# Hybrid gated-delta, gated-MLP and short-convolution block with feed-forward and gated projection

A Trainium2 kernel in Tile, and a series of changes to it. Each change is traced through the code, then its result is given.

The kernel normalises 512 tokens, runs three mixers (a spatial gating unit, eight gated-delta heads and a short convolution), and then a feed-forward and a gated projection. Most large products split fp32 operands into a high and a low part and add three matmuls in PSUM; the feed-forward uses a seven-product block scheme whose `w_ff2` weight sums are built by DMA copies and accumulating DMAs into `qd`. Python generators, stepped by `tick`, `count` and explicit `next` calls, interleave this side work with the matmul loops. Pool `r1` has one slot for tag `XH` and one for tag `XL`, reused in turn by mixer inputs, feed-forward inputs, the scratch `uscr` (tag `XH` alone) and the gate inputs. Tile derives the semaphores and slot hand-overs from the traced accesses, and `keep_in_program_order` fixes the order of selected DMAs.

## The inputs

The reference program's inputs, by name, type and shape:

~~~text
x: float32 [1, 512, 2048]
p: float32 [1, 1, 512, 256]
norm_mix: float32 [1, 2048]
w_in: float32 [1, 2048, 6672]
sg_ln_g: float32 [1, 512]
sg_ln_b: float32 [1, 512]
sg_w: float32 [1, 4, 128, 128]
sg_b: float32 [1, 4, 128]
sc_conv: float32 [1, 3, 512]
gdn_conv: float32 [1, 4, 3072]
gdn_a_log: float32 [1, 8]
gdn_dt_bias: float32 [1, 8]
gdn_norm: float32 [1, 128]
out_norm_a: float32 [1, 512]
out_norm_b: float32 [1, 512]
w_o: float32 [1, 2048, 2048]
norm_ffn: float32 [1, 2048]
w_ff1: float32 [1, 2048, 8192]
w_ff2: float32 [1, 8192, 2048]
norm_ple: float32 [1, 2048]
w_ple_gate: float32 [1, 2048, 2048]
w_ple_proj: float32 [1, 256, 2048]
norm_final: float32 [2048]
~~~

## The kernel

This version passes the check below. Parts that the changes do not touch are left out, as marked.

~~~python
from contextlib import ExitStack
import numpy as np
import concourse.bass as bass
import concourse.tile as tile
from concourse import mybir
from concourse.masks import make_identity
from concourse._compat import with_exitstack
F32 = mybir.dt.float32
F32R = mybir.dt.float32r
BF16 = mybir.dt.bfloat16
U8 = mybir.dt.uint8
AF = mybir.ActivationFunctionType
ALU = mybir.AluOpType
AX = mybir.AxisListType
PSUM = bass.MemoryType.PSUM
P = 128
S = 512
NT = S // P
D = 2048
KD = D // P
DFF = 8192
H = 8
EPS = 1e-6
SG0, SC0, QKV0, Z0, AB0 = 0, 1024, 2560, 5632, 6656
NLEV = 7
WAIT = 20
Y = (13, 1, 3, 3, 10, 6, 1, 3, 3, 2, 2, 4, 12)
BASE = 16
PUMP = 3
XC = (1024, 2048, 2048, 2048)
RING = 2816
# ... lines 32 to 34 left out
HS = S // 2
PAIRS = range(KD // 2)
XSLOT = (0, 6, 5, 4, 1, 3, 2)
NXR = 8
AHEAD1 = 200
NG = DFF // 256
NST = NG // 2
FW = D // 2
def block_levels():
    i = np.arange(P)[:, None]
    j = np.arange(P)[None, :]
    low = np.zeros((P, P), np.float32)
    for l in range(NLEV):
        b = 1 << l
        low[((i // (2 * b)) == (j // (2 * b))) & ((i & b) != 0) & ((j & b) == 0)] = l + 1
    return low
@with_exitstack
def hybrid_block(ctx: ExitStack, tc: tile.TileContext, x, p, norm_mix, w_in, sg_ln_g, sg_ln_b, sg_w,
# ... lines 53 to 61 left out
    const = ctx.enter_context(tc.tile_pool(name="const", bufs=1))
    dram = ctx.enter_context(tc.tile_pool(name="dram", bufs=1, space=bass.MemoryType.DRAM))
    r1 = ctx.enter_context(tc.tile_pool(name="r1", bufs=1))
    r2 = ctx.enter_context(tc.tile_pool(name="r2", bufs=2))
    wst = ctx.enter_context(tc.tile_pool(name="wst", bufs=1))
    ring = [wst.tile([P, RING], dt, name=nm) for nm, dt in (("wraw", F32), ("wh", F32R), ("wl", F32R))]
    spot = [0]
    small = ctx.enter_context(tc.tile_pool(name="small", bufs=2))
    gsp = tc.tile_pool(name="gs", bufs=1, side="right")
    gs = gsp.__enter__()
    sgctx = ExitStack()
    uvp = sgctx.enter_context(tc.tile_pool(name="uvp", bufs=1))
    uvg = uvp.tile([P, NT, 1024], F32, name="uvg")
    xctx = ExitStack()
    xp = xctx.enter_context(tc.tile_pool(name="xp", bufs=1))
    xt = [xp.tile([P, D], F32, name=f"x{tt}") for tt in range(NT)]
    gm = xp.tile([P, D], F32, name="gm")
    junk = xp.tile([P, D], BF16, name="junk")
    rh, rl = (r2.tile([P, KD, 256], F32R, name="r2") for _ in range(2))
# ... lines 81 to 92 left out
    ident = const.tile([P, P], F32, name="ident")
    make_identity(nc, ident)
    ones = gs.tile([P, P], F32, name="ones")
    nc.vector.memset(ones, 1.0)
    triu = gs.tile([P, P], F32, name="triu")
    strict = gs.tile([P, P], F32, name="strict")
# ... lines 99 to 102 left out
    eps = const.tile([P, 1], F32, name="eps")
    nc.vector.memset(eps, EPS)
    warm = const.tile([P, 1], F32, name="warm")
    nc.scalar.activation(warm, eps, AF.Square)
    mhalf = const.tile([P, 32], F32, name="mhalf")
    nc.vector.memset(mhalf, -0.5)
    lev = gs.tile([P, NLEV - 5, P], U8, name="lev")
    levf = gs.tile([P, P], F32, name="levf")
# ... lines 111 to 113 left out
    rows = gs.tile([P, P], F32, name="rows")
# ... lines 115 to 126 left out
    rows2 = gs.tile([2 * KD, P], F32, name="rows2")
    for i, src in enumerate((norm_ffn, norm_ple)):
        nc.sync.dma_start(rows2[i * KD:(i + 1) * KD], src.rearrange("o (g q) -> (o g) q", q=P))
    alog = gs.tile([P, H], F32, name="alog")
    nc.sync.dma_start(alog, gdn_a_log.broadcast_to([P, H]))
    dtb = gs.tile([P, H], F32, name="dtb")
    nc.sync.dma_start(dtb, gdn_dt_bias.broadcast_to([P, H]))
    def rstd(dst, ssq, n, count):
        ms = small.tile([P, n], F32, name="rs_ms")
        nc.vector.tensor_scalar(ms, ssq, 1.0 / count, EPS, ALU.mult, ALU.add)
        nc.gpsimd.tensor_tensor(dst, ms, mhalf[:, :n], ALU.pow)
    def bc(ap, n):
        return ap.unsqueeze(2).broadcast_to([ap.shape[0], ap.shape[1], n])
    def mid(ap, n):
        return ap.unsqueeze(1).broadcast_to([ap.shape[0], n, ap.shape[1]])
    def place(n):
        at = spot[0] if spot[0] + n <= RING else 0
        spot[0] = at + n
        return at
# ... lines 146 to 148 left out
        def view(t):
            t = t[:, at:at + n]
            if len(shape) == 1:
                return t
            if len(shape) == 2:
                return t.rearrange("q (a b) -> q a b", a=shape[0])
            return t.rearrange("q (a b c) -> q a b c", a=shape[0], b=shape[1])
# ... lines 156 to 167 left out
    def seg_parts(wdram, segs, k0, kc):
        parts = []
        o = 0
        for c0, c in segs:
            parts.append((lambda v, o=o, c=c: v[:, :, o:o + c],
                          wdram[k0 * P:(k0 + kc) * P, c0:c0 + c].rearrange("(a q) c -> q a c", q=P)))
            o += c
        return parts
    ahead = [0]
    qd = [[dram.tile([P, 2, FW + 16], F32, name=f"q{i}_{st}")[:, :, :FW] for st in range(NST)] for i in range(4)]
    w2v = w_ff2.rearrange("(st b a q) c -> st a q b c", b=2, a=2, q=P)
    def w2block(st, a, f):
        return w2v[st, a][:, :, f * FW:(f + 1) * FW]
    NP = 4 * NST
    def piece(v, i):
        b, r = i // 2 % 2, i % 2 * (P // 2)
        return v[r:r + P // 2, b]
    def copy(q, i, a, f):
        if 0 <= i < NP:
            src = piece(w2block(i // 4, a, f), i)
            tc.keep_in_program_order(nc.sync.dma_start(piece(qd[q][i // 4], i), src))
            yield
    def add(q, i, other):
        if 0 <= i < NP:
            src = piece(other(i // 4), i)
            tc.keep_in_program_order(nc.gpsimd.dma_start(piece(qd[q][i // 4], i), src, accum_op=ALU.add))
            yield
    def chain(*gens):
        for gen in gens:
            yield from gen
    def b12(st):
        return w2block(st, 0, 1)
    def presum():
        for i in range(NP + 2):
            yield from chain(copy(0, i, 0, 0), add(0, i - 1, b12), copy(2, i, 1, 1), add(2, i - 1, b12),
                             copy(1, i, 1, 1), add(1, i - 2, lambda st: qd[0][st]))
        for i in range(NP + 2):
            yield from chain(copy(3, i, 1, 0), add(3, i - 2, lambda st: qd[1][st]))
    sums = presum()
    pace = [0, 0]
    def count(n=1):
        pace[0] += n
        if not pace[1]:
            pace[0] = 0
        while pace[1] and pace[0] >= pace[1]:
            pace[0] -= pace[1]
            next(sums, None)
    bg = []
    def later(gen, wait=PUMP):
        bg.append([gen, wait])
    def step(entry):
        try:
            entry[1] = next(entry[0]) or PUMP
        except StopIteration:
            bg.remove(entry)
    def pump():
        for entry in list(bg):
            step(entry)
    def drain():
        while bg:
            pump()
    def tick():
        for entry in list(bg):
            entry[1] -= 1
            if entry[1] <= 0:
                step(entry)
    def mm3(ps, ah, al, bh, bl, start, stop):
        nc.tensor.matmul(ps, ah, bh, start=start, stop=False)
        nc.tensor.matmul(ps, ah, bl, start=False, stop=False)
        nc.tensor.matmul(ps, al, bh, start=False, stop=stop)
    def split(dh, dl, src, scale=None):
        if scale is None:
            nc.scalar.copy(dh, src)
            nc.vector.tensor_tensor(dl, src, dh.bitcast(F32), ALU.subtract)
        else:
            nc.scalar.activation(dh, src, AF.Copy, scale=scale)
            nc.vector.scalar_tensor_tensor(dl, src, scale, dh.bitcast(F32), ALU.mult, ALU.subtract)
    def transpose_split(pool, tag, src, th, tl, kt, tt):
        ps = pool.tile([P, 4, P], F32, name=tag)
        for q in range(4):
            nc.tensor.transpose(ps[:, q], src[:, q * P:(q + 1) * P], ident)
        split(th[:, kt:kt + 4, tt * P:(tt + 1) * P], tl[:, kt:kt + 4, tt * P:(tt + 1) * P], ps)
    pp = ctx
    pd = pp.enter_context(tc.tile_pool(name="pd", bufs=4, space=PSUM))
    pg = pp.enter_context(tc.tile_pool(name="pg", bufs=4, space=PSUM))
    XH = r1.tile([P, KD, S], F32R, name="XH")
    XL = r1.tile([P, KD, S], F32R, name="XL")
    def mix(k):
        return mixH[k // 8][:, k % 8], mixL[k // 8][:, k % 8]
# ... lines 257 to 268 left out
    def feature_major(src, nb, nk, kc, psums):
        for k0 in range(0, nk, kc):
            wh, wl = wload((kc, nb, P), src(k0, kc))
            for a in range(kc):
                k = k0 + a
                for b in range(nb):
                    ps = psums[b]
                    nc.tensor.matmul(ps, wh[:, a, b], XH[:, k], start=k == 0, stop=False)
                    nc.tensor.matmul(ps, wl[:, a, b], XH[:, k], start=False, stop=False)
                    nc.tensor.matmul(ps, wh[:, a, b], XL[:, k], start=False, stop=k == nk - 1)
                    tick()
    def col_blocks(w, cols):
        def src(k0, kc):
            return [(lambda v, b=b: v[:, :, b], w[k0 * P:(k0 + kc) * P, c:c + P].rearrange("(a q) c -> q a c", q=P))
                    for b, c in enumerate(cols)]
        return src
    ab = gs.tile([P, NT, 16], F32, name="ab")
    def gelu(tt, ps, segs):
        o = 0
        for c0, c in segs:
            nc.scalar.activation(uvg[:, tt, c0:c0 + c], ps[:, o:o + c], AF.Gelu_apprx_tanh)
            o += c
    for c in range(4):
        ps = pd.tile([P, 512], F32, name="d")
        nc.tensor.matmul(ps, ones[:1], gm[:1, c * 512:(c + 1) * 512], start=True, stop=True)
        nc.vector.tensor_copy(gm[:, c * 512:(c + 1) * 512], ps)
    for tt in range(NT):
        xv = xt[tt]
        n = D // XC[tt]
        ssq = small.tile([P, n], F32, name="xssq")
# ... lines 299 to 301 left out
        if n > 1:
            s1 = small.tile([P, 1], F32, name="xs1")
            nc.vector.tensor_reduce(s1, ssq, AX.X, ALU.add)
            ssq = s1
        rs = small.tile([P, 1], F32, name="xrs")
# ... lines 307 to 315 left out
    for tt in range(NT):
        ps = pd.tile([P, 512], F32, name="d")
# ... lines 318 to 323 left out
    ps = pg.tile([P, P], F32, name="g")
    nc.tensor.transpose(ps[:, :nrows], rows[:nrows], ident[:nrows, :nrows])
    ccol = gs.tile([P, P], F32, name="ccol")
    nc.vector.tensor_copy(ccol[:, :nrows], ps[:, :nrows])
    ps = pg.tile([P, P], F32, name="g")
    nc.tensor.transpose(ps[:, :2 * KD], rows2, ident[:2 * KD, :2 * KD])
    gcol = const.tile([P, 2 * KD], F32, name="gcol")
    nc.vector.tensor_copy(gcol, ps[:, :2 * KD])
    def cslice(nm):
        r0, n = cols[nm]
        return ccol[:, r0:r0 + n]
# ... lines 335 to 338 left out
    def mats(t):
        return t.rearrange("(n j) i -> j n i", n=NT)[:P]
    def diag(t):
        v = t[:]
        return bass.AP(tensor=v.tensor, offset=v.offset, ap=[[BASE * (P + 1), NT * P // BASE], [P, BASE], [1, BASE]])
    av, bv = ab[:, :, 0:8], ab[:, :, 8:16]
    g = gs.tile([P, NT, H], F32, name="gg")
    beta = gs.tile([P, NT, H], F32, name="beta")
    e3 = gs.tile([P, 3, NT, H], F32, name="e3")
    gh = gs.tile([P, NT, H], F32R, name="gh")
    gl = gs.tile([P, NT, H], F32R, name="gl")
    strir = gs.tile([P, P], F32R, name="strir")
    nc.vector.tensor_copy(strir, strict)
    sp = gs.tile([P, NT, H], F32, name="sp")
    t1 = gs.tile([P, NT, H], F32, name="t1")
    t2 = gs.tile([P, NT, H], F32, name="t2")
    t3 = gs.tile([P, NT, H], F32, name="t3")
    m8 = gs.tile([P, NT, H], U8, name="m8")
    nea = gs.tile([P, H], F32, name="nea")
    decd = [dram.tile([P, NT * P], F32, name=f"dec{h}") for h in range(H)]
    atd = [dram.tile([NT * (P + 1), P], F32, name=f"at{h}") for h in range(H)]
    td = [dram.tile([NT * (P + 1), P], F32, name=f"td{h}") for h in range(H)]
    nb = NT * P // BASE
    betad = dram.tile([S, H], F32, name="betad")
    betab = gs.tile([nb, BASE, H], F32, name="betab")
    eyeb = gs.tile([nb, BASE, BASE], F32, name="eyeb")
# ... lines 365 to 367 left out
    def prep():
# ... lines 369 to 390 left out
        ps = pg.tile([P, 3, NT * H], F32, name="g")
# ... lines 392 to 398 left out
        zero = sg.tile([P, NT, P], F32, name="de", bufs=2)
# ... lines 400 to 403 left out
        for h in range(H + 1):
            if h < H:
                gms[h] = [sg.tile([P, NT, P], F32R, name="gm" + nm, bufs=2) for nm in "hl"]
                for eng, t, v in zip((nc.gpsimd, nc.vector), gms[h], (gh, gl)):
                    eng.tensor_tensor(t, mid(triu, NT), bc(v[:, :, h].bitcast(F32), P), ALU.mult)
            if h:
                ps = pg.tile([P, NT, P], F32, name="g")
                for i, t in enumerate(gms[h - 1]):
                    nc.tensor.matmul(ps, strir, t, start=i == 0, stop=i == 1)
                dec = sg.tile([P, NT, P], F32, name="de", bufs=2)
# ... lines 414 to 419 left out
    sg = sgctx.enter_context(tc.tile_pool(name="sg", bufs=1))
    lng = sg.tile([P, 512], F32, name="lng")
    nc.scalar.dma_start(lng, sg_ln_g.unsqueeze(0).broadcast_to([P, 512]))
    lnb = sg.tile([P, 512], F32, name="lnb")
    nc.scalar.dma_start(lnb, sg_ln_b.unsqueeze(0).broadcast_to([P, 512]))
    sw = sg.tile([P, 4, P], F32, name="sw")
    nc.scalar.dma_start(sw, sg_w.rearrange("h t s -> t h s"))
    swps = pg.tile([P, 4, P], F32, name="g")
    for h in range(4):
        nc.tensor.transpose(swps[:, h], sw[:, h], ident)
    swT = sg.tile([P, 4, P], F32, name="swT")
    nc.vector.tensor_tensor(swT, swps, mid(triu, 4), ALU.mult)
    mixH = [r2.tile([P, 8, S], F32R, name="r2")]
    mixL = [r2.tile([P, 8, S], F32R, name="r2")]
    vn = sg.tile([P, NT, 512], F32, name="vn")
    def ln():
        for tt in range(NT):
            v = uvg[:, tt, 512:].rearrange("q (h d) -> q h d", h=4)
            mu = sg.tile([P, 4], F32, name="mu", bufs=2)
# ... lines 439 to 442 left out
            sq = sg.tile([P, 4, P], F32, name="sgsq", bufs=2)
            nc.scalar.activation(sq, vc, AF.Square)
            var = sg.tile([P, 4], F32, name="var", bufs=2)
            nc.vector.tensor_reduce(var, sq, AX.X, ALU.add)
            rs = sg.tile([P, 4], F32, name="sgrs", bufs=2)
# ... lines 448 to 455 left out
    ps = [pd.tile([P, 512], F32, name="d") for _ in range(NT)]
# ... lines 457 to 463 left out
    ps = [pg.tile([P, 512], F32, name="g") for _ in range(NT)]
# ... lines 465 to 468 left out
    def sgu():
        yas = {}
        for i in range(4 + 3):
            if i < 4:
                hs = slice(i * P, (i + 1) * P)
                ps = pg.tile([P, NT, P], F32, name="g")
                nc.tensor.matmul(ps, swT[:, i], vn[:, :, hs], start=True, stop=True)
                ya = yas[i] = sg.tile([P, NT, P], F32, name="ya", bufs=4)
                nc.vector.scalar_tensor_tensor(ya, ps, sgb[:, i:i + 1], uvg[:, :, hs], ALU.add, ALU.mult)
                sq = sg.tile([P, 4, P], F32, name="sgsq", bufs=2)
                nc.scalar.activation(sq, ya, AF.Square)
                var = sg.tile([P, 4], F32, name="var", bufs=2)
                nc.vector.tensor_reduce(var, sq, AX.X, ALU.add)
                rs = sg.tile([P, 4], F32, name="sgrs", bufs=2)
                rstd(rs, var, 4, P)
                nc.vector.tensor_tensor(ya, ya, bc(rs, P), ALU.mult)
            if i >= 3:
                ps = pg.tile([P, NT, P], F32, name="g")
# ... lines 487 to 491 left out
    mixd = [dram.tile([P, S], F32, name=f"mix{h}") for h in range(H)]
    gctx = ExitStack()
    if True:
        def conv(dst, src, taps, n, c):
            nc.scalar.activation(dst, src, AF.Copy, scale=taps[:, n - 1, c:c + 1])
            for j in range(1, n):
                nc.vector.scalar_tensor_tensor(dst[:, j:], src[:, :S - j], taps[:, n - 1 - j, c:c + 1], dst[:, j:],
                                               ALU.mult, ALU.add)
        def to_token(src):
            ps = pg.tile([P, NT, P], F32, name="g")
            for n in range(NT):
                nc.tensor.transpose(ps[:, n], src[:, n * P:(n + 1) * P], ident)
            return ps
        def back(src):
            return to_token(src.rearrange("q a b -> q (a b)"))
        def ssq_of(src, nm, junk=None):
            r = gd.tile([P, NT], F32, name=nm, bufs=2)
            for n in range(NT):
                nc.scalar.activation(src[:, n] if junk is None else junk[:, n], src[:, n], AF.Square,
                                     accum_out=r[:, n:n + 1])
            return r
        def front(c, nm, ps):
            a = gd.tile([P, S], F32, name="f" + nm, bufs=1 if nm == "v" else 2)
            conv(a, ps, gcw, 4, c["h"] + {"q": 0, "k": 8, "v": 16}[nm])
            nc.scalar.activation(a, a, AF.Silu)
            c[nm] = a
        def gate_z(c, ps):
            c["z"] = gd.tile([P, S], F32, name="zs", bufs=2)
            nc.scalar.activation(c["z"], ps, AF.Silu)
        def gdn(c):
            h, f = c["h"], c
            bt = beta[:, :, h]
            dec = gd.tile([P, NT, P], F32, name="dec", bufs=2)
            nc.sync.dma_start(dec.rearrange("q a b -> q (a b)"), decd[h])
            yield Y[0]
            ps = pg.tile([P, NT, P], F32, name="g")
            for n in range(NT):
                nc.tensor.matmul(ps[:, n], f["k"][:, n * P:(n + 1) * P], f["k"][:, n * P:(n + 1) * P],
                                 start=True, stop=True)
            AT = gd.tile([P, NT, P], F32, name="AT", bufs=2)
            nc.vector.tensor_tensor(AT, ps, dec, ALU.mult)
            nc.sync.dma_start(mats(atd[h]), AT)
            blk = gd.tile([nb, BASE, BASE], F32, name="blk")
            nc.sync.dma_start(blk, diag(atd[h]))
            yield Y[1]
            kps = to_token(f["k"])
            kt = gd.tile([P, NT, P], F32, name="kt", bufs=2)
            nc.vector.tensor_copy(kt, kps)
            kss = ssq_of(kps, "kss")
            krs = gd.tile([P, NT], F32, name="krs", bufs=2)
            rstd(krs, kss, NT, 1.0)
            br = gd.tile([P, NT], F32, name="br", bufs=2)
            nc.vector.tensor_tensor(br, bt, krs, ALU.mult)
            nrho = gd.tile([P, NT], F32, name="nrho", bufs=2)
            nc.vector.scalar_tensor_tensor(nrho, br, -1.0, krs, ALU.mult, ALU.mult)
            nber = gd.tile([P, NT], F32, name="nber", bufs=2)
            nc.vector.tensor_tensor(nber, e3[:, 0, :, h], nrho, ALU.mult)
            eg, etr, el = (e3[:, i, :, h] for i in range(3))
            yield Y[2]
            ps = to_token(f["q"])
            qss = ssq_of(ps, "qss")
            qrs = gd.tile([P, NT], F32, name="qrs", bufs=2)
# ... lines 554 to 556 left out
            ps = pg.tile([P, NT, P], F32, name="g")
            for n in range(NT):
                nc.tensor.matmul(ps[:, n], f["k"][:, n * P:(n + 1) * P], f["q"][:, n * P:(n + 1) * P],
                                 start=True, stop=True)
            inT = gd.tile([P, NT, P], F32, name="inT", bufs=2)
            nc.vector.tensor_tensor(inT, ps, dec, ALU.mult)
            rb = gd.tile([nb, BASE], F32, name="rb")
# ... lines 564 to 567 left out
            nc.vector.scalar_tensor_tensor(rb, rb, -1.0, betab[:, :, h], ALU.mult, ALU.mult)
            nc.gpsimd.tensor_tensor(blk, blk, mid(rb, BASE), ALU.mult)
            tb = gd.tile([nb, BASE, BASE], F32, name="tb")
            nc.gpsimd.tensor_copy(tb, eyeb)
            for j in range(BASE - 1):
                m = BASE - 1 - j
                pr = gd.tile([nb, BASE, BASE], F32, name="tbp", bufs=2)
                nc.gpsimd.tensor_tensor(pr[:, :m, :j + 1], blk[:, j, j + 1:].unsqueeze(2).broadcast_to([nb, m, j + 1]),
                                        tb[:, j, :j + 1].unsqueeze(1).broadcast_to([nb, m, j + 1]), ALU.mult)
                nc.gpsimd.tensor_tensor(tb[:, j + 1:, :j + 1], tb[:, j + 1:, :j + 1], pr[:, :m, :j + 1], ALU.add)
            nc.gpsimd.dma_start(diag(td[h]), tb)
            while "v" not in f:
                yield 1
            yield Y[4]
            ps = to_token(f["v"])
            vb = gd.tile([P, NT, P], F32, name="vb", bufs=2)
            nc.vector.tensor_tensor(vb, ps, bc(br, P), ALU.mult)
            yield WAIT
            while h and not done[h - 1]:
                yield 1
            T = gd.tile([P, NT, P], F32, name="T")
            nc.gpsimd.dma_start(T, mats(td[h]))
            U = gd.tile([P, NT, P], F32, name="U")
            yield Y[5]
            nc.scalar.copy(U, back(T))
            for l in range(BASE.bit_length() - 1, NLEV):
                yield Y[6]
                ps = pg.tile([P, NT, P], F32, name="g")
                for n in range(NT):
                    nc.tensor.matmul(ps[:, n], AT[:, n], T[:, n], start=True, stop=True)
                pr = gd.tile([P, NT, P], F32, name="pr")
                nc.vector.tensor_tensor(pr, ps, bc(nrho, P), ALU.mult)
                yield Y[7]
                ps = pg.tile([P, NT, P], F32, name="g")
                if l < NLEV - 1:
                    for n in range(NT):
                        nc.tensor.matmul(ps[:, n], U[:, n], pr[:, n], start=True, stop=True)
                    nc.vector.copy_predicated(T, mid(lev[:, l - 4], NT), ps)
                    yield Y[8]
                    nc.scalar.copy(U, back(T))
                else:
                    for n in range(NT):
                        nc.tensor.matmul(ps[:, n], pr[:, n], U[:, n], start=True, stop=True)
                    nc.scalar.copy(U[:P // 2, :, P // 2:], ps[:P // 2, :, P // 2:])
            o = gd.tile([P, NT, P], F32, name="o")
            st = None
            for n in range(NT):
                ks, qs = f["k"][:, n * P:(n + 1) * P], f["q"][:, n * P:(n + 1) * P]
                yield Y[9]
                if n:
                    ps = pg.tile([P, P], F32, name="g")
                    nc.tensor.matmul(ps, ks, st, start=True, stop=True)
                    w = gd.tile([P, P], F32, name="w")
                    nc.vector.scalar_tensor_tensor(w, ps, nber[:, n:n + 1], vb[:, n], ALU.mult, ALU.add)
                else:
                    w = vb[:, 0]
                if n:
                    yield Y[10]
                ps = pg.tile([P, P], F32, name="g")
                nc.tensor.matmul(ps, U[:, n], w, start=True, stop=True)
                vw = gd.tile([P, P], F32, name="vw")
                nc.scalar.copy(vw, ps)
                if n < NT - 1:
                    vt = gd.tile([P, P], F32, name="vt")
                    nc.vector.tensor_scalar(vt, ps, etr[:, n:n + 1], None, ALU.mult)
                    yield Y[11]
                    ps = pg.tile([P, P], F32, name="g")
                    nc.tensor.matmul(ps, kt[:, n], vt, start=True, stop=True)
                    st2 = gd.tile([P, P], F32, name="st", bufs=2)
                    if n:
                        nc.vector.scalar_tensor_tensor(st2, st, el[:, n:n + 1], ps, ALU.mult, ALU.add)
                    else:
                        nc.vector.tensor_copy(st2, ps)
                if n:
                    ps = pg.tile([P, P], F32, name="g")
                    nc.tensor.matmul(ps, qs, st, start=True, stop=True)
                    nc.scalar.activation(o[:, n], ps, AF.Copy, scale=eg[:, n:n + 1])
                ps = pg.tile([P, P], F32, name="g")
                nc.tensor.matmul(ps, inT[:, n], vw, start=True, stop=True)
                if n:
                    nc.vector.tensor_tensor(o[:, n], o[:, n], ps, ALU.add)
                else:
                    nc.vector.tensor_copy(o[:, n], ps)
                if n < NT - 1:
                    st = st2
            oss = ssq_of(o, "oss", junk=gd.tile([P, NT, P], F32, name="pr"))
            cc = gd.tile([P, NT], F32, name="cc", bufs=2)
            nc.vector.tensor_tensor(cc, qrs, qrs, ALU.mult)
            nc.vector.tensor_tensor(cc, cc, oss, ALU.mult)
            ors = gd.tile([P, NT], F32, name="ors", bufs=2)
            rstd(ors, cc, NT, P)
            nc.vector.tensor_tensor(ors, ors, qrs, ALU.mult)
            nc.vector.tensor_tensor(o, o, bc(ors, P), ALU.mult)
            yield Y[12]
            ps = back(o)
            zs = f["z"]
            nc.vector.scalar_tensor_tensor(zs, ps.rearrange("q a b -> q (a b)"), gno, zs, ALU.mult, ALU.mult)
            nc.gpsimd.dma_start(mixd[h], zs)
            done[h] = True
        done = [False] * H
        gd = None
        pace[1] = 0.8
        for h in range(H):
            c = {"h": h}
            ps = [pd.tile([P, S], F32, name="d") for _ in range(2)]
            if h == 0:
                drain()
                later(sgu())
            feature_major(col_blocks(w_in, [QKV0 + 1024 + h * P, QKV0 + h * P]), 2, KD, KC2, ps)
            if h == 0:
                drain()
                sgctx.close()
                sct = tc.tile_pool(name="sct", bufs=1, side="right")
                sc = sct.__enter__()
                gd = gctx.enter_context(tc.tile_pool(name="gd", bufs=1))
# ... lines 683 to 685 left out
            front(c, "q", ps[1])
            later(gdn(c))
            ps = [pd.tile([P, S], F32, name="d") for _ in range(2)]
            feature_major(col_blocks(w_in, [QKV0 + 2048 + h * P, Z0 + h * P]), 2, KD, KC2, ps)
            front(c, "v", ps[0])
            gate_z(c, ps[1])
        def short_conv(gi, ps):
            t = sc.tile([P, S], F32, name="st", bufs=2)
            nc.scalar.copy(t, ps[1])
            nc.vector.tensor_tensor(t, t, ps[2], ALU.mult)
            y = sc.tile([P, S], F32, name="sy")
            conv(y, t, scw, 3, gi)
            nc.vector.tensor_tensor(y, y, ps[0], ALU.mult)
            sq = sc.tile([P, S], F32, name="st", bufs=2)
# ... lines 700 to 702 left out
            sps = pg.tile([P, S], F32, name="g")
            nc.tensor.matmul(sps, ones, sq, start=True, stop=True)
            rs = sc.tile([P, S], F32, name="st", bufs=2)
            nc.scalar.activation(rs, sps, AF.Sqrt, bias=eps, scale=1.0 / P)
            nc.vector.reciprocal(rs, rs)
            nc.vector.tensor_tensor(y, y, rs, ALU.mult)
            mh, ml = mix(4 + gi)
            split(mh, ml, y, onb[:, gi:gi + 1])
        for gi in range(4):
            pace[1] = 0 if gi == 2 else 0.8
            ps = [pd.tile([P, S], F32, name="d") for _ in range(3)]
            feature_major(col_blocks(w_in, [SC0 + 512 * i + gi * P for i in range(3)]), 3, KD, 2, ps)
            if gi == 1:
                drain()
                gctx.close()
                r2b = ctx.enter_context(tc.tile_pool(name="r2b", bufs=2))
                res = ctx.enter_context(tc.tile_pool(name="res", bufs=1))
                mixH.append(r2b.tile([P, 8, S], F32R, name="r2"))
                mixL.append(r2b.tile([P, 8, S], F32R, name="r2"))
                for h in range(H):
                    if h % 2 == 0:
                        mt2 = res.tile([P, 4, HS], F32, name="xs").rearrange("q (t a) b -> q t (a b)", t=2)
                    mt = mt2[:, h % 2]
                    nc.gpsimd.dma_start(mt, mixd[h])
                    split(*mix(8 + h), mt)
            gen = short_conv(gi, ps)
            next(gen)
            later(gen)
    hs = []
    hctx = ctx.enter_context(ExitStack())
    hsd = dram.tile([NT, P, D], F32, name="hsd")
    def load_residual():
        yield from ()
        sct.__exit__(None, None, None)
        gsp.__exit__(None, None, None)
        hp = hctx.enter_context(tc.tile_pool(name="hp", bufs=1))
        for tt in range(NT):
            t = hp.tile([P, D], F32, name=f"h{tt}")
            nc.scalar.dma_start(t, x[tt * P:(tt + 1) * P])
            hs.append(t)
    last = bg.pop()
    later(chain(last[0], load_residual()), last[1])
    XH = r1.tile([P, KD, S], F32R, name="XH")
    XL = r1.tile([P, KD, S], F32R, name="XL")
    sets = [0]
    def banks(n=NT):
        pool, nm = ((pd, "d"), (pg, "g"))[sets[0] % 2]
        sets[0] += 1
        return [pool.tile([P, 512], F32, name=nm) for _ in range(n)], pool, nm
    def accumulate(tt, c, ps, scale=None):
        hc = hs[tt][:, c * 512:(c + 1) * 512]
        if scale is None:
            nc.vector.tensor_tensor(hc, hc, ps, ALU.add)
        else:
            nc.vector.scalar_tensor_tensor(hc, ps, scale[:, tt:tt + 1], hc, ALU.mult, ALU.add)
        return hc
    def grow(src, c):
        t = res.tile([P, 4, HS], F32, name="xs")[:, :2].rearrange("q a b -> q (a b)")
        nc.scalar.dma_start(t, src[:, c * 512:(c + 1) * 512].broadcast_to([P, 512]))
        return t
    def plain_tile(k, pool, nm, g0):
        ps = pool.tile([P, S], F32, name=nm)
        for tt in range(NT):
            nc.tensor.transpose(ps[:, tt * P:(tt + 1) * P], hs[tt][:, k * P:(k + 1) * P], ident)
        split(XH[:, k], XL[:, k], ps, gcol[:, g0 + k:g0 + k + 1])
    def fast_tiles(j, pool, nm):
        ps = []
        for k in (2 * j, 2 * j + 1):
            t = pool.tile([P, S], F32, name=nm)
# ... lines 772 to 775 left out
        xs = res.tile([P, 4, HS], F32, name="xs")
        lo, hi = slice(0, HS), slice(HS, S)
        def fma(dst, i, half, other, op):
            nc.vector.scalar_tensor_tensor(dst, ps[i][:, half], g[i], other, ALU.mult, op)
# ... lines 780 to 809 left out
    def rcols(ss, nm):
        s1 = res.tile([P, NT], F32, name=nm + "s")
        nc.vector.tensor_reduce(s1, ss, AX.X, ALU.add)
        r = res.tile([P, NT], F32, name=nm)
        rstd(r, s1, NT, D)
        return r
    ss = res.tile([P, NT, 4], F32, name="ss1")
    extra = {}
    for part in (1, 0):
        for c in range(4):
# ... lines 820 to 824 left out
            if part:
                for tt in range(NT):
                    accumulate(tt, c, ps[tt])
                if c == 3:
                    xb = [r2b.tile([P, 16, HS], F32R, name="r2") for _ in range(2)]
                    xr = res.tile([P, NXR, HS], F32R, name="xr")
# ... lines 831 to 833 left out
            else:
                if c == 3:
                    s7t = r2.tile([P, 16, HS], F32, name="r2")
                    hb = r2.tile([P, 16, HS], F32R, name="r2")
# ... lines 838 to 842 left out
    def load_p(pool, nm):
        for k in range(2):
            ptok = res.tile([P, 4, HS], F32, name="xs")[:, :2].rearrange("q a (b c) -> q (a b) c", b=2)
            nc.scalar.dma_start(ptok, p.rearrange("(a q) c -> q a c", q=P)[:, :, k * P:(k + 1) * P])
            yield 5
            ps = pool.tile([P, NT, P], F32, name=nm)
# ... lines 849 to 852 left out
    ss2 = res.tile([P, NT, 4], F32, name="ss2")
    hd = [dram.tile([7, P, 4, HS], F32, name=f"hd{i}") for i in range(NG // 4)]
    def pair_combos(v):
        b = v.rearrange("q (a b) -> q a b", b=P)
        nc.vector.tensor_tensor(b[:, 4:6], b[:, 0:4:3], b[:, 1:2].broadcast_to([P, 2, P]), ALU.subtract)
        nc.vector.tensor_tensor(b[:, 1], b[:, 3], b[:, 4], ALU.add)
        nc.vector.tensor_tensor(b[:, 6], b[:, 2], b[:, 1], ALU.subtract)
    def moving(j):
        k = 2 * j
        e = list(zip(*([t[:, q] for t in z for q in range(t.shape[1])] for z in extra[j])))
        return {0: (XH[:, k, :HS], XL[:, k, :HS]), 2: (XH[:, k + 1, :HS], XL[:, k + 1, :HS]), 3: e[2],
                6: (XH[:, k + 1, HS:], XL[:, k + 1, HS:]), 4: e[0], 1: e[1], 5: (XH[:, k, HS:], XL[:, k, HS:])}
    def up3(ps, wh, wl, x, start, stop):
        nc.tensor.matmul(ps, wh, x[0], start=start, stop=False)
        nc.tensor.matmul(ps, wl, x[0], start=False, stop=False)
        nc.tensor.matmul(ps, wh, x[1], start=False, stop=stop)
    def targets(pool, nm):
        ba, bb, bc_, bd = (pool.tile([P, 2, HS], F32, name=nm) for _ in range(4))
        return ba, bb, bc_, bd, {0: bc_[:, 0], 2: ba[:, 0], 3: bd[:, 0], 6: ba[:, 1], 4: bc_[:, 1], 1: bb[:, 0],
                                 5: bb[:, 1]}
    def up_end(g, ba, bb, bc_, bd):
# ... lines 874 to 882 left out
        nc.scalar.activation(s[:, :4], s[:, :4], AF.Square)
        nc.vector.tensor_tensor(s[:, 4:6], s[:, 0:4:3], s[:, 2:3].broadcast_to([P, 2, HS]), ALU.subtract)
        nc.vector.tensor_tensor(s[:, 6], s[:, 0], s[:, 5], ALU.add)
        nc.vector.tensor_tensor(s[:, 2], s[:, 6], s[:, 1], ALU.subtract)
        nc.gpsimd.dma_start(hd[g // 4][:, :, g % 4].rearrange("m q c -> q m c"), s)
    def up_pairwise(g, pool, nm):
        *bk, dst = targets(pool, nm)
# ... lines 890 to 901 left out
    def up_products(g, pool, nm):
        *bk, dst = targets(pool, nm)
        raw = wp[g % 2]
        wv = w_ff1[:, g * 256:(g + 1) * 256].rearrange("(a q) c -> q a c", q=P)
        at = [raw[:, i::2, c:c + P] for i in range(2) for c in (0, P)]
        with tc.high_priority(offset=ahead[0]):
            for a in range(0, KD, 8):
                nc.sync.dma_start(raw[:, a:a + 8], wv[:, a:a + 8])
        order = (0, 2, 3, 4, 5, 1, 6)
        home = {0: 0, 2: 2, 3: 3, 4: 0, 5: 1, 1: 3, 6: 2}
        for i, m in enumerate(order):
            wh, wl = (t[up_at[0] % len(t)] for t in wide)
            up_at[0] += 1
            with tc.high_priority(offset=ahead[0]):
                o = [t.rearrange("q (a b) -> q a b", b=P) for t in (wh, wl)]
                nc.scalar.copy(o[0], at[home[m]])
                nc.vector.tensor_tensor(o[1], at[home[m]], o[0].bitcast(F32), ALU.subtract)
                if m == 2:
                    nc.vector.tensor_tensor(at[0], at[0], at[1], ALU.subtract)
                if m == 3:
                    nc.vector.tensor_tensor(at[1], at[3], at[1], ALU.subtract)
                    nc.vector.tensor_tensor(at[3], at[3], at[0], ALU.add)
                    nc.vector.tensor_tensor(at[2], at[2], at[3], ALU.subtract)
            count()
            for j in PAIRS:
                ws = slice(j * P, (j + 1) * P)
                up3(dst[m], wh[:, ws], wl[:, ws], moving(j)[m], j == 0 and m not in (4, 1, 6),
                    j == len(PAIRS) - 1 and m not in (0, 2, 5))
        up_end(g, *bk)
    up_at = [0]
    pace[1] = 0
    up_pairwise(0, pd, "d")
    up_pairwise(1, pg, "g")
    spot[0] = 0
    drain()
    hctx.close()
    wpp = hctx.enter_context(tc.tile_pool(name="wp", bufs=1))
    wp = [wpp.tile([P, KD, 256], F32, name=f"wp{i}") for i in range(2)]
    flat = hb.rearrange("q a b -> q (a b)")
    wide = [[ring[1 + i][:, :FW], ring[1 + i][:, FW:2 * FW], flat[:, i * FW:(i + 1) * FW]] for i in range(2)]
    pace[1] = 1.1
    for g in range(2, NG):
        up_products(g, *((pd, "d"), (pg, "g"))[g % 2])
    hctx.close()
    hp = hctx.enter_context(tc.tile_pool(name="hp2", bufs=1))
    hs[:] = [hp.tile([P, D], F32, name=f"h{tt}") for tt in range(NT)]
    def reload():
        for tts, cs in (((0, 1), (0, 1)), (range(NT), (2, 3)), ((2, 3), (0, 1))):
            for tt in tts:
                for c in cs:
                    cc = slice(c * 512, (c + 1) * 512)
                    tc.keep_in_program_order(nc.sync.dma_start(hs[tt][:, cc], hsd[tt][:, cc]))
                    yield
    nrf = res.tile([P, NT], F32, name="nrf")
    nc.vector.tensor_scalar(nrf, rf, -1.0, None, ALU.mult)
    wx = r2b.tile([P, 4, FW], F32R, name="r2")
    xw = res.tile([P, NXR, HS], F32, name="xr").rearrange("q (a b) c -> q a (b c)", a=2)
    cuts = [slice(0, FW), slice(FW, 2 * FW)]
    wslots = [(ring[0][:, c], ring[1][:, c], ring[2][:, c]) for c in cuts] + \
             [(xw[:, i], wx[:, i], wx[:, 2 + i]) for i in range(2)]
    xs0 = res.tile([P, 4, HS], F32, name="xs")
    uscr = r1.tile([P, 12, 512], F32, name="XH")
    spare = [uscr[:, o:o + 2].rearrange("q a (b c) -> q (a b) c", b=2) for o in (8, 10)]
    def b2(a, f):
        return lambda kp: w_ff2[(2 * kp + a) * P:(2 * kp + a + 1) * P, f * FW:(f + 1) * FW]
    def q2(i):
        return lambda kp: qd[i][kp // 2][:, kp % 2]
    def xraw(i):
        return (xs0, s7t[:, :4], *spare)[i] if i < 4 else s7t[:, 4 * (i % 4):4 * (i % 4) + 4]
    def xparts(i):
        o = 8 * ((i + 1) % 2)
        return hb[:, o:o + 4], hb[:, o + 4:o + 8]
    def xload(i):
        if i < 8 * len(XSLOT):
            nc.sync.dma_start(xraw(i), hd[i % 8][XSLOT[i // 8]])
    def xsplit(i):
        if i < 8 * len(XSLOT):
            split(*xparts(i), xraw(i))
    def product(m, wsrc):
        pool, nm = ((pd, "d"), (pg, "g"))[m % 2]
        ps = [[pool.tile([P, 512], F32, name=nm) for _ in range(2)] for _ in range(2)]
        for kp in range(NG):
            n = m * NG + kp
            rv, wh, wl = wslots[n % len(wslots)]
            with tc.high_priority(offset=ahead[0]):
                if n == 0:
                    xload(0)
                    xload(1)
                    xsplit(0)
                if kp % 4 == 0:
                    xh, xl = xparts(n // 4)
                    xload(n // 4 + 2)
                if kp % 4 == 1:
                    xsplit(n // 4 + 1)
                nc.sync.dma_start(rv, wsrc(kp))
                split(wh, wl, rv)
            if kp % 4 == 0 and (m or kp >= 8):
                next(loads, None)
            if kp % 2:
                next(sums, None)
            for t in range(2):
                ts = slice(t * P, (t + 1) * P)
                for f in range(2):
                    fs = slice(f * 512, (f + 1) * 512)
                    mm3(ps[t][f], xh[:, kp % 4, ts], xl[:, kp % 4, ts], wh[:, fs], wl[:, fs], kp == 0, kp == NG - 1)
                tick()
        return ps
    def gain(tt, c, src, sign=1):
        hc = hs[tt][:, c * 512:(c + 1) * 512]
        sc_ = (rf if sign > 0 else nrf)[:, tt:tt + 1]
        nc.vector.scalar_tensor_tensor(hc, src, sc_, hc, ALU.mult, ALU.add)
    def square(tt, c, junk):
        nc.scalar.activation(junk, hs[tt][:, c * 512:(c + 1) * 512], AF.Square, accum_out=ss2[:, tt, c:c + 1])
    PAIR4 = [(t, f) for t in range(2) for f in range(2)]
    def u(t, f):
        return uscr[:, 2 * t + f]
    def tmp(t, f):
        return uscr[:, 4 + 2 * t + f]
    loads = reload()
    ps = product(0, b2(0, 0))
    for t, f in PAIR4:
        nc.scalar.copy(u(t, f), ps[t][f])
        gain(t, f, ps[t][f])
    ps = product(1, q2(1))
    for t, f in PAIR4:
        nc.vector.tensor_tensor(u(t, f), u(t, f), ps[t][f], ALU.subtract)
    ps = product(2, q2(0))
    for t, f in PAIR4:
# ... lines 1030 to 1032 left out
    for _ in loads:
        pass
    ps = product(3, q2(2))
    for t, f in PAIR4:
# ... lines 1037 to 1040 left out
    for _ in sums:
        pass
    ps = product(4, b2(1, 0))
    for t, f in PAIR4:
# ... lines 1045 to 1047 left out
    for t, f in PAIR4:
        gain(2 + t, f, ps[t][f])
        square(2 + t, f, ps[t][f])
    XH = r1.tile([P, KD, S], F32R, name="XH")
    XL = r1.tile([P, KD, S], F32R, name="XL")
    pk = r2b.tile([P, 8, S], F32R, name="r2")
    pH, pL = pk[:, 0:2], pk[:, 2:4]
    def tiles(k0, k1, pool, nm):
        for k in range(k0, k1):
            plain_tile(k, pool, nm, KD)
            yield
    later(chain(tiles(0, KD // 2, pg, "g"), load_p(pg, "g")))
    ps = product(6, b2(1, 1))
    drain()
    for t, f in PAIR4:
        gain(t, 2 + f, ps[t][f], -1)
        square(t, 2 + f, ps[t][f])
    later(tiles(KD // 2, KD, pd, "d"))
    sets[0] = 1
    spot[0] = 0
    rp = res.tile([P, NT], F32, name="rp")
    def scale_cols():
        s1 = res.tile([P, NT], F32, name="rps")
        nc.vector.tensor_reduce(s1, ss2, AX.X, ALU.add)
        rstd(rp, s1, NT, D)
        yield
    later(scale_cols())
    ss = res.tile([P, NT, 5], F32, name="ss3")
    pjs = r2b.tile([P, 2, NT, 512], F32, name="r2")
    def ple(c):
        ps, pool, nm = banks()
        token_major(w_ple_proj, [(c * 512, 512)], lambda k: pH[:, k], lambda k: pL[:, k], 2, ps, KC3)
        for tt in range(NT):
            nc.scalar.copy(pjs[:, c % 2, tt], ps[tt])
    def finish(tt, c0, n, i, ps, gr):
        pj = pjs[:, (c0 // 512) % 2, tt, c0 % 512:c0 % 512 + n]
        hc = hs[tt][:, c0:c0 + n]
        nc.scalar.activation(ps[:, :n], ps[:, :n], AF.Sigmoid, scale=rp[:, tt:tt + 1])
        nc.vector.tensor_tensor(pj, pj, ps[:, :n], ALU.mult)
        nc.vector.tensor_tensor(hc, hc, pj, ALU.add)
        nc.scalar.activation(ps[:, :n], hc, AF.Square, accum_out=ss[:, tt, i:i + 1])
        nc.vector.tensor_tensor(hc, hc, gr[:, c0 % 512:c0 % 512 + n], ALU.mult)
    xh, xl = lambda k: XH[:, k], lambda k: XL[:, k]
    ple(0)
    ple(1)
    for c0, n, i in ((0, 512, 0), (512, 512, 1), (1024, 512, 2), (1536, 256, 3)):
        if i in (1, 2):
            ple(i + 1)
        gr = grow(norm_final.unsqueeze(0), c0 // 512)
        ps, pool, nm = banks()
        token_major(w_ple_gate, [(c0, n)], xh, xl, KD, ps, KC3 if n == 512 else 2 * KC3)
        for tt in range(NT):
            finish(tt, c0, n, i, ps[tt], gr)
    drain()
    rh = r2.tile([P, KD, 256], F32R, name="r2")
    rl = r2b.tile([P, KD, 256], F32R, name="r2")
    for k0 in range(0, KD, 2 * KC3):
        ks = slice(k0, k0 + 2 * KC3)
        wload((2 * KC3, 256), seg_parts(w_ple_gate, [(1792, 256)], k0, 2 * KC3), dst=(rh[:, ks], rl[:, ks]))
    ps, pool, nm = banks()
    for tt in range(NT):
# ... lines 1109 to 1112 left out
        s1 = small.tile([P, 1], F32, name="fs")
        nc.vector.tensor_reduce(s1, ss[:, tt], AX.X, ALU.add)
        rr = small.tile([P, 1], F32, name="fr")
        rstd(rr, s1, 1, D)
        ht = hs[tt]
        for c0, c1, on_act in ((0, 768, 1), (768, D, 0)):
            hc = ht[:, c0:c1]
            if on_act:
                nc.scalar.activation(hc, hc, AF.Copy, scale=rr)
            else:
                nc.vector.tensor_scalar(hc, hc, rr, None, ALU.mult)
            nc.sync.dma_start(out[tt * P:(tt + 1) * P, c0:c1], hc)
_INS = ['x', 'p', 'norm_mix', 'w_in', 'sg_ln_g', 'sg_ln_b', 'sg_w', 'sg_b', 'sc_conv', 'gdn_conv',
        'gdn_a_log', 'gdn_dt_bias', 'gdn_norm', 'out_norm_a', 'out_norm_b', 'w_o', 'norm_ffn', 'w_ff1',
        'w_ff2', 'norm_ple', 'w_ple_gate', 'w_ple_proj', 'norm_final']
_OUTS = [((1, 512, 2048), 'float32')]
def kernel(**inputs):
# ... lines 1130 to 1134 left out
    for name, a in named:
        arrays[f"in_{name}_dram"] = a
        args.append(nc.dram_tensor(f"in_{name}_dram", a.shape, mybir.dt.from_np(a.dtype), kind="ExternalInput").ap())
    for i, (shape, dtype) in enumerate(_OUTS):
        args.append(nc.dram_tensor(f"out_{i}_dram", shape, mybir.dt.from_np(np.dtype(dtype)), kind="ExternalOutput").ap())
# ... lines 1140 to 1144 left out
~~~

## The check

Each version is built for the chip and then run in the instruction-level simulator with its race detector on. The run must end, and the outputs must be finite and agree with the reference within bounds. A version can fail by a data race (a PSUM bank conflict among them), a semaphore race, a deadlock, NaN or inf, wrong values, a read of memory that it has not written, or a refusal by the build. The simulator fills memory that was never written with NaN and refuses most reads of bytes that still belong to an earlier tile. Tile gives a tile its slot at its first write; tiles of one tag take their slots in the order in which the code first writes them, while other ready work may be reordered; a deadlock over slots is found when the kernel is built.

## Change 1, to the kernel above

~~~diff
--- before.py
+++ after.py
@@ -709,7 +709,7 @@
             mh, ml = mix(4 + gi)
             split(mh, ml, y, onb[:, gi:gi + 1])
         for gi in range(4):
-            pace[1] = 0 if gi == 2 else 0.8
+            pace[1] = 0 if gi == 2 else 0.7
             ps = [pd.tile([P, S], F32, name="d") for _ in range(3)]
             feature_major(col_blocks(w_in, [SC0 + 512 * i + gi * P for i in range(3)]), 3, KD, 2, ps)
             if gi == 1:
@@ -1017,6 +1017,27 @@
         return uscr[:, 2 * t + f]
     def tmp(t, f):
         return uscr[:, 4 + 2 * t + f]
+    stg = r1.tile([P, 8, FW], F32, name="XL")
+    qg = [dram.tile([P, 4, FW], F32, name=f"qg{i}") for i in range(KD // 2)]
+    def gate_sums():
+        for i in range(KD // 2):
+            v = stg[:, 4 * (i % 2):4 * (i % 2) + 4]
+            for a in range(2):
+                src = w_ple_gate[(2 * i + a) * P:(2 * i + a + 1) * P].rearrange("q (b c) -> q b c", b=2)
+                tc.keep_in_program_order(nc.sync.dma_start(v[:, 2 * a:2 * a + 2], src))
+                yield
+            for _ in range(6):
+                yield
+            nc.vector.tensor_tensor(v[:, 0:2], v[:, 0:2], v[:, 1::2], ALU.add)
+            yield
+            nc.vector.tensor_tensor(v[:, 3], v[:, 3], v[:, 0], ALU.add)
+            yield
+            nc.vector.tensor_tensor(v[:, 2], v[:, 2], v[:, 3], ALU.add)
+            yield
+            tc.keep_in_program_order(nc.gpsimd.dma_start(qg[i], v))
+            for _ in range(6):
+                yield
+    extra_work = gate_sums()
     loads = reload()
     ps = product(0, b2(0, 0))
     for t, f in PAIR4:
@@ -1048,8 +1069,10 @@
     for t, f in PAIR4:
         gain(2 + t, f, ps[t][f])
         square(2 + t, f, ps[t][f])
-    XH = r1.tile([P, KD, S], F32R, name="XH")
-    XL = r1.tile([P, KD, S], F32R, name="XL")
+    for _ in extra_work:
+        pass
+    mst = r1.tile([P, 28, HS], F32, name="XL")
+    gdm = [dram.tile([7, P, 4, HS], F32, name=f"gdm{i}") for i in range(2)]
     pk = r2b.tile([P, 8, S], F32R, name="r2")
     pH, pL = pk[:, 0:2], pk[:, 2:4]
     def tiles(k0, k1, pool, nm):
@@ -1062,10 +1085,10 @@
     for t, f in PAIR4:
         gain(t, 2 + f, ps[t][f], -1)
         square(t, 2 + f, ps[t][f])
-    later(tiles(KD // 2, KD, pd, "d"))
     sets[0] = 1
     spot[0] = 0
     rp = res.tile([P, NT], F32, name="rp")
+    nrp = res.tile([P, NT], F32, name="nrp")
     def scale_cols():
         s1 = res.tile([P, NT], F32, name="rps")
         nc.vector.tensor_reduce(s1, ss2, AX.X, ALU.add)
~~~

The change lowers the `short_conv` loop's pace to 0.7, adds a `gate_sums` generator staging through `stg`, replaces the late `XH`/`XL` allocations with `mst`, and drops the second `tiles` call. Two things are to be checked: whether the `XH` and `XL` that `plain_tile` names still own their slots beside `uscr` and `stg`, and whether every k block that the `w_ple_gate` product reads is written first.

`plain_tile` looks up `XH` and `XL` when it is called. With the late allocations gone, the names still mean the pair that `moving` reads in the up products. `r1` has one slot per tag, and `uscr` carries tag `XH`. Its first write is `xload(2)` at `kp == 0` of product 0, since `xraw(2)` is `spare[0]`, that is `uscr[:, 8:10]`.

The older `XH` frees that slot only after its last accesses: the `split(XH[:, k], XL[:, k], ...)` of the queued `tiles`, and the gate's reads through `xh`. `plain_tile` transposes `hs[0]`, into which `gain(t, f, ps[t][f])` adds product 0. Product 0 at `kp` 8 to 11 multiplies `xparts(2)`, split from `xraw(2)`. The load waits for the slot, the slot for the transposes, the transposes for product 0, and product 0 for the load. The older `XL` is held against `stg` too, but `stg` is first loaded when `extra_work` runs, traced later.

Only k blocks 0 to 7 are rewritten, so blocks 8 to 15 would feed stale feed-forward values to the gate. That needs execution; the build stops on the circle.

Verdict: it deadlocks.

Result: the version deadlocked.

~~~text
DeadlockException: Deadlock detected!
Tile XH_15067 (needed by I-15085, InstDMACopy from kernel.py::976) is waiting for a slot of tag 'XH' (without tag= or offset=, a tile's tag is its name) of pool 'r1' (bufs=1); all of that tag's slots are held by XH_6888.
Tile xs_18639 (needed by I-18640, InstDMACopy from kernel.py::846) is waiting for a slot of tag 'xs' (without tag= or offset=, a tile's tag is its name) of pool 'res' (bufs=1); all of that tag's slots are held by xs_18567.
If the tiles on a line above must be live at the same time, raise bufs= for their tag or give some of them another tag.
  line 1163, in kernel: with tile.TileContext(nc) as tc:
~~~

## Change 2, to the kernel above

~~~diff
--- before.py
+++ after.py
@@ -590,25 +590,33 @@
             U = gd.tile([P, NT, P], F32, name="U")
             yield Y[5]
             nc.scalar.copy(U, back(T))
+            hf = P // 2
             for l in range(BASE.bit_length() - 1, NLEV):
+                b = 1 << l
+                def low(t):
+                    return t.rearrange("q (a two b) -> q a two b", two=2, b=b)[:, :, 0]
+                def flat(t):
+                    return t.rearrange("q (a b) -> q a b", b=b)
                 yield Y[6]
-                ps = pg.tile([P, NT, P], F32, name="g")
+                ps = pg.tile([P, NT, hf], F32, name="g")
                 for n in range(NT):
-                    nc.tensor.matmul(ps[:, n], AT[:, n], T[:, n], start=True, stop=True)
-                pr = gd.tile([P, NT, P], F32, name="pr")
-                nc.vector.tensor_tensor(pr, ps, bc(nrho, P), ALU.mult)
+                    nc.tensor.matmul(flat(ps[:, n]), AT[:, n], low(T[:, n]), start=True, stop=True)
+                pr = gd.tile([P, NT, P], F32, name="pr")[:, :, :hf]
+                nc.vector.tensor_tensor(pr, ps, bc(nrho, hf), ALU.mult)
                 yield Y[7]
-                ps = pg.tile([P, NT, P], F32, name="g")
+                ps = pg.tile([P, NT, hf], F32, name="g")
                 if l < NLEV - 1:
                     for n in range(NT):
                         nc.tensor.matmul(ps[:, n], U[:, n], pr[:, n], start=True, stop=True)
-                    nc.vector.copy_predicated(T, mid(lev[:, l - 4], NT), ps)
+                    m = low(lev[:, l - 4]).unsqueeze(1).broadcast_to([P, NT, hf // b, b])
+                    nc.vector.copy_predicated(T.rearrange("q n (a two b) -> q n a two b", two=2, b=b)[:, :, :, 0], m,
+                                              ps.rearrange("q n (a b) -> q n a b", b=b))
                     yield Y[8]
                     nc.scalar.copy(U, back(T))
                 else:
                     for n in range(NT):
-                        nc.tensor.matmul(ps[:, n], pr[:, n], U[:, n], start=True, stop=True)
-                    nc.scalar.copy(U[:P // 2, :, P // 2:], ps[:P // 2, :, P // 2:])
+                        nc.tensor.matmul(ps[:hf, n], pr[:, n], U[:, n, hf:], start=True, stop=True)
+                    nc.scalar.copy(U[:hf, :, hf:], ps[:hf])
             o = gd.tile([P, NT, P], F32, name="o")
             st = None
             for n in range(NT):
~~~

The change makes each inverse level in `gdn` compute only the 64 columns whose level bit is clear, packed into half-width `ps` and `pr`. Two things are to be checked: whether the columns that `low` selects from `T` and `lev` match the packed order of `ps` at every `l`, and whether the last level's `ps[:hf]` holds exactly the block that belongs in `U[:hf, :, hf:]`.

`l` runs 4, 5, 6, so `b` is 16, 32, 64. `low` splits 128 columns into `(a two b)` and keeps half 0: 4 runs of 16, 2 of 32, or 1 of 64, always 64 columns with bit `b` clear. `flat(ps[:, n])` has the same `a` by `b` shape, so packed column order equals the order of `low(T[:, n])`. At `l` 4 and 5 both matmuls use `T` or `pr` as the moving operand, so every output column depends on one input column alone. `copy_predicated` views `T`, the mask and `ps` all as `[P, NT, a, b]`. `block_levels` marks only columns with `(j & b) == 0`, so the 64 dropped columns were never stored. The four matmuls fill disjoint columns of one bank; the Trainium skill's PSUM page says a start clears written-bits, not data.

At `l` = 6 the packed columns are 0 to 63 unchanged. With `pr[:, n]` stationary, `ps[:hf, n]` has 64 rows, one per such column, against `U[:, n, hf:]`. That is rows 0 to 63, columns 64 to 127 of the full product, exactly `U[:hf, :, hf:]`. Rows 64 to 127 of `ps` are neither written nor read.

Verdict: it passes the check.

Result: the version passed the check.

## Change 3, to the kernel above

~~~diff
--- before.py
+++ after.py
@@ -1062,10 +1062,10 @@
     for t, f in PAIR4:
         gain(t, 2 + f, ps[t][f], -1)
         square(t, 2 + f, ps[t][f])
-    later(tiles(KD // 2, KD, pd, "d"))
     sets[0] = 1
     spot[0] = 0
     rp = res.tile([P, NT], F32, name="rp")
+    nrp = res.tile([P, NT], F32, name="nrp")
     def scale_cols():
         s1 = res.tile([P, NT], F32, name="rps")
         nc.vector.tensor_reduce(s1, ss2, AX.X, ALU.add)
~~~

The change removes the queued `tiles(KD // 2, KD, pd, "d")` call and declares a small tile `nrp` in `res`. Two things are to be checked: whether `res` has room for `nrp` and nothing reads it before a write, and whether every block of `XH` and `XL` that `token_major` reads for `w_ple_gate` has been written in those tiles.

`nrp` is `[P, NT]` in fp32, 16 bytes a partition. No printed line writes or reads it, and its tag is its own, so it takes no other tile's slot in `res` and exposes no unwritten value.

`XH` and `XL` are allocated anew after the sixth product, and `plain_tile` is what fills them, one k block per call. The remaining call, `tiles(0, KD // 2, pg, "g")`, covers k = 0 to 7. The gate passes `xh`, `xl` and `KD` to `token_major`, so it reads `XH[:, k]` for all 16 blocks, and nothing writes blocks 8 to 15.

A block is 512 fp32 values, 2 KiB. Blocks 8 to 15 are bytes 16 to 32 KiB of the slot. The previous holder of tag `XH` is `uscr`, `[P, 12, 512]`, 24 KiB; its entries 8 to 11, the two `spare` buffers, lie at bytes 16 to 24 KiB. Reading blocks 8 to 11 of the new `XH` therefore reads bytes that still belong to `uscr`, which the simulator refuses. A chip would multiply the gate weights by that leftover data.

Verdict: it reads memory that it has not written, or goes out of bounds.

Result: the version read memory that it had not written, or went out of bounds.

~~~text
RuntimeError: Attempt to read data for sbuf tensor XH_18230 (id: 672) accessed memory that's potentially conflicting with
  - XH_15051 (line 963, id: 671)
~~~

## Change 4, to the kernel above

~~~diff
--- before.py
+++ after.py
@@ -1017,6 +1017,27 @@
         return uscr[:, 2 * t + f]
     def tmp(t, f):
         return uscr[:, 4 + 2 * t + f]
+    stg = r1.tile([P, 8, FW], F32, name="XL")
+    qg = [dram.tile([P, 4, FW], F32, name=f"qg{i}") for i in range(KD // 2)]
+    def gate_sums():
+        for i in range(KD // 2):
+            v = stg[:, 4 * (i % 2):4 * (i % 2) + 4]
+            for a in range(2):
+                src = w_ple_gate[(2 * i + a) * P:(2 * i + a + 1) * P].rearrange("q (b c) -> q b c", b=2)
+                tc.keep_in_program_order(nc.sync.dma_start(v[:, 2 * a:2 * a + 2], src))
+                yield
+            for _ in range(6):
+                yield
+            nc.vector.tensor_tensor(v[:, 0:2], v[:, 0:2], v[:, 1::2], ALU.add)
+            yield
+            nc.vector.tensor_tensor(v[:, 3], v[:, 3], v[:, 0], ALU.add)
+            yield
+            nc.vector.tensor_tensor(v[:, 2], v[:, 2], v[:, 3], ALU.add)
+            yield
+            tc.keep_in_program_order(nc.gpsimd.dma_start(qg[i], v))
+            for _ in range(6):
+                yield
+    extra_work = gate_sums()
     loads = reload()
     ps = product(0, b2(0, 0))
     for t, f in PAIR4:
@@ -1048,8 +1069,10 @@
     for t, f in PAIR4:
         gain(2 + t, f, ps[t][f])
         square(2 + t, f, ps[t][f])
-    XH = r1.tile([P, KD, S], F32R, name="XH")
-    XL = r1.tile([P, KD, S], F32R, name="XL")
+    for _ in extra_work:
+        pass
+    mst = r1.tile([P, 28, HS], F32, name="XL")
+    gdm = [dram.tile([7, P, 4, HS], F32, name=f"gdm{i}") for i in range(2)]
     pk = r2b.tile([P, 8, S], F32R, name="r2")
     pH, pL = pk[:, 0:2], pk[:, 2:4]
     def tiles(k0, k1, pool, nm):
~~~

The change adds a `gate_sums` generator that stages `w_ple_gate` through `stg` into `qg`, runs it out after the sixth product, and replaces the late `XH`/`XL` allocations with `mst` and `gdm`. Two things are to be checked: whether `stg` and `mst` can take the `XL` slot given every access to the earlier `XL`, and whether the `XH` that `plain_tile` writes owns its bytes after `uscr`.

`stg` carries tag `XL`, of which `r1` has one slot; `mst` carries it too, but no line writes `mst`, so it never asks for the slot. The older `XL` is read by `moving` in the up products. With the late allocations removed, it is also the tile that `plain_tile` writes after the sixth product, so it still holds the slot when `extra_work` traces the first `stg` load.

The name `XH` likewise still means the older tile, and `uscr` needs that tag's only slot much sooner: `xload(2)` at `kp == 0` of product 0 writes `xraw(2)`, which is `spare[0]` inside `uscr`. The slot is freed after the last access to the older `XH`, which now includes both `tiles` generators and the gate's reads. Those transposes read `hs[tt]`; `hs[0]` and `hs[1]` receive product 0 through `gain(t, f, ps[t][f])`. Product 0 needs `xparts(2)` for `kp` 8 to 11, and `xsplit(2)` makes it from `xraw(2)`.

So `uscr` waits for the older `XH`, that tile for the transposes, these for product 0, and product 0 for `uscr`. With one slot, none can move.

Verdict: it deadlocks.

Result: the version deadlocked.

~~~text
DeadlockException: Deadlock detected!
Tile XH_15051 (needed by I-15069, InstDMACopy from kernel.py::976) is waiting for a slot of tag 'XH' (without tag= or offset=, a tile's tag is its name) of pool 'r1' (bufs=1); all of that tag's slots are held by XH_6883.
Tile xs_18639 (needed by I-18640, InstDMACopy from kernel.py::846) is waiting for a slot of tag 'xs' (without tag= or offset=, a tile's tag is its name) of pool 'res' (bufs=1); all of that tag's slots are held by xs_18567.
If the tiles on a line above must be live at the same time, raise bufs= for their tag or give some of them another tag.
  line 1163, in kernel: with tile.TileContext(nc) as tc:
~~~

## Change 5, to the kernel above

~~~diff
--- before.py
+++ after.py
@@ -939,7 +939,7 @@
     wp = [wpp.tile([P, KD, 256], F32, name=f"wp{i}") for i in range(2)]
     flat = hb.rearrange("q a b -> q (a b)")
     wide = [[ring[1 + i][:, :FW], ring[1 + i][:, FW:2 * FW], flat[:, i * FW:(i + 1) * FW]] for i in range(2)]
-    pace[1] = 1.1
+    pace[1] = 0.88
     for g in range(2, NG):
         up_products(g, *((pd, "d"), (pg, "g"))[g % 2])
     hctx.close()
@@ -1062,7 +1062,6 @@
     for t, f in PAIR4:
         gain(t, 2 + f, ps[t][f], -1)
         square(t, 2 + f, ps[t][f])
-    later(tiles(KD // 2, KD, pd, "d"))
     sets[0] = 1
     spot[0] = 0
     rp = res.tile([P, NT], F32, name="rp")
~~~

The change lowers the pace for the `up_products` loop from 1.1 to 0.88 and removes the queued `tiles(KD // 2, KD, pd, "d")` call. Two things are to be checked: whether the `presum` copies and adds still complete each `qd` block before a product reads it, and whether every block of `XH` and `XL` that the `w_ple_gate` product reads has been written.

`count` adds 1 per weight piece, and each time `pace[0]` reaches `pace[1]` it takes one step of `sums`. The loop makes 30 times 7 = 210 counts: about 190 steps at 1.1 and about 238 at 0.88. The order of copies and adds inside `presum` is unchanged, so every write of `qd` is traced no later than in the version it starts from, and `for _ in sums` still runs out the rest before product 4. The first place holds.

The late `XH` and `XL` are filled block by block by `plain_tile`. With the second call gone, `tiles(0, KD // 2, pg, "g")` writes k = 0 to 7 only. `token_major(w_ple_gate, ...)` receives `xh`, `xl` and `KD` = 16, so blocks 8 to 15 are read without a write.

At 2 KiB a block, blocks 8 to 11 are bytes 16 to 24 KiB of the slot of tag `XH`. Its last holder was `uscr`, 12 rows of 2 KiB, and those bytes are its rows 8 to 11. The gate's read meets bytes still owned by `uscr`, which the simulator refuses; on a chip the operand would be stale scratch.

Verdict: it reads memory that it has not written, or goes out of bounds.

Result: the version read memory that it had not written, or went out of bounds.

~~~text
RuntimeError: Attempt to read data for sbuf tensor XH_18230 (id: 672) accessed memory that's potentially conflicting with
  - XH_15099 (line 963, id: 671)
~~~
